# A change to a kernel

A Trainium2 kernel in Tile for eight cores. Each change is traced through the code before it is run; then its result is given, and at the end why.

## The inputs

From the reference program:

~~~python
D_MODEL = 1024
BATCH = 1
SEQ = 1024
DEPTH = 2
GRID_W = 64
CTX_LEN = 256
N_MIXERS = 2
D_FF = 4 * D_MODEL
N_MOD = 6
NORM_EPS = 1e-6
MLA_HEADS = 8
MLA_NOPE = 128
MLA_ROPE = 64
MLA_V = 128
MLA_Q_RANK = 384
MLA_KV_RANK = 256
ROPE_BASE = 10000.0
Q_BLOCK = 128
GLA_HEADS = 4
GLA_DK = D_MODEL // 2 // GLA_HEADS
GLA_DV = D_MODEL // GLA_HEADS
GLA_GATE_RANK = 16
GLA_TAU = 16.0
GLA_CHUNK = 64
kernel_name = 'hybrid_mla_gla_diffusion_trunk'
_drawn_inputs = setup_float32
def setup_float32(seed: int = 0) -> dict:
    key = jax.random.key(0)
    ks = jax.random.split(key, 32)
    D = D_MODEL
    n_a = (DEPTH + N_MIXERS - 1) // N_MIXERS
    n_b = DEPTH // N_MIXERS
    def nrm(k, shape, scale):
        return jax.random.normal(k, shape, jnp.float32) * scale
    return {
        'x': nrm(ks[0], (BATCH, SEQ, D), 1.0),
        'c': nrm(ks[1], (BATCH, D), 1.0),
        'ctx': nrm(ks[2], (BATCH, CTX_LEN, D), 1.0),
        'c_ctx': nrm(ks[3], (D,), 1.0),
        'ada_w': nrm(ks[4], (DEPTH, D, N_MOD * D), 0.5 * D ** -0.5),
        'ada_b': nrm(ks[5], (DEPTH, N_MOD * D), 0.02),
        'norm_g': 1.0 + nrm(ks[6], (DEPTH, 4, D), 0.02),
        'mlp_w1': nrm(ks[7], (DEPTH, D, D_FF), D ** -0.5),
        'mlp_w2': nrm(ks[8], (DEPTH, D_FF, D), D_FF ** -0.5),
        'mla_w_dq': nrm(ks[9], (n_a, D, MLA_Q_RANK), D ** -0.5),
        'mla_g_q': 1.0 + nrm(ks[10], (n_a, MLA_Q_RANK), 0.02),
        'mla_w_uq': nrm(ks[11], (n_a, MLA_Q_RANK, MLA_HEADS * (MLA_NOPE + MLA_ROPE)), MLA_Q_RANK ** -0.5),
        'mla_w_dkv': nrm(ks[12], (n_a, D, MLA_KV_RANK + MLA_ROPE), D ** -0.5),
        'mla_g_kv': 1.0 + nrm(ks[13], (n_a, MLA_KV_RANK), 0.02),
        'mla_w_ukv': nrm(ks[14], (n_a, MLA_KV_RANK, MLA_HEADS * (MLA_NOPE + MLA_V)), MLA_KV_RANK ** -0.5),
        'mla_w_o': nrm(ks[15], (n_a, MLA_HEADS * MLA_V, D), (MLA_HEADS * MLA_V) ** -0.5),
        'gla_w_q': nrm(ks[16], (n_b, D, GLA_HEADS * GLA_DK), D ** -0.5),
        'gla_w_k': nrm(ks[17], (n_b, D, GLA_HEADS * GLA_DK), D ** -0.5),
        'gla_w_v': nrm(ks[18], (n_b, D, GLA_HEADS * GLA_DV), D ** -0.5),
        'gla_w_r': nrm(ks[19], (n_b, D, GLA_HEADS * GLA_DV), D ** -0.5),
        'gla_w_gate1': nrm(ks[20], (n_b, 2, D, GLA_GATE_RANK), D ** -0.5),
        'gla_w_gate2': nrm(ks[21], (n_b, 2, GLA_GATE_RANK, GLA_HEADS * GLA_DK), GLA_GATE_RANK ** -0.5),
        'gla_b_gate': nrm(ks[22], (n_b, 2, GLA_HEADS * GLA_DK), 0.1),
        'gla_g_o': 1.0 + nrm(ks[23], (n_b, GLA_DV), 0.02),
        'gla_w_o': nrm(ks[24], (n_b, GLA_HEADS * GLA_DV, D), (GLA_HEADS * GLA_DV) ** -0.5),
    }
def setup_float32(seed=0):
    import zlib
    import numpy as np
    out = dict(_drawn_inputs(seed))
    spreads = {}
    factors = {'norm_g': 2.887, 'mla_g_q': 8.0, 'mla_g_kv': 6.382, 'gla_b_gate': 3.213, 'gla_g_o': 8.0}
    for name, (base, spread) in spreads.items():
        noise = np.random.default_rng([zlib.crc32(name.encode()), seed]).standard_normal(out[name].shape)
        drawn = base * np.exp(spread * noise) if base else spread * noise
        out[name] = jnp.asarray(drawn.astype(out[name].dtype))
    for name, factor in factors.items():
        out[name] = (out[name] * factor).astype(out[name].dtype)
    return out
def setup_inputs():
    return {k: jnp.asarray(v).astype(jnp.bfloat16) for k, v in setup_float32(0).items()}
~~~

## The kernel

This version passes the check below. Parts that the changes do not touch are left out, as marked.

~~~python
import numpy as np
import ml_dtypes
import concourse.bass as bass
from concourse import mybir
A8 = ("core_a", "core_b", "hbm")
bf = mybir.dt.bfloat16
f32 = mybir.dt.float32
u16 = mybir.dt.uint16
f16 = mybir.dt.float16
AF = mybir.ActivationFunctionType
Op = mybir.AluOpType
AX = mybir.AxisListType
GROUPS = [list(range(8))]
EPS = 1e-6
SC = (128 + 64) ** -0.5
def input_shard_spec():
    return {
        "x": (None, A8, None),
        "ctx": (None, A8, None),
        "ada_w": (None, None, A8),
        "ada_b": (None, A8),
        "mlp_w1": (None, None, A8),
        "mlp_w2": (None, A8, None),
        "mla_w_uq": (None, None, A8),
        "mla_w_ukv": (None, None, A8),
    }
def _consts():
    ident = np.eye(128, dtype=np.float32)
    ones = np.ones((128, 128), np.float32)
    r = np.arange(128)
    dup = (r[:, None] % 64 == r[None, :] % 64).astype(np.float32)
    upper = (r[None, :] >= r[:, None]).astype(np.float32)
    lower = (r[None, :] <= r[:, None]).astype(np.float32)
    sel = np.repeat((r < 64).astype(np.float32)[:, None], 256, axis=1)
    a = np.concatenate([ident, ones, dup, upper, lower], axis=1)
    t = np.arange(1024)
    inv = 10000.0 ** (-np.arange(0, 32, 2, dtype=np.float32) / 32)
    j = np.arange(64)
    pos = np.where((j // 32)[:, None] == 0, (t // 64)[None, :], (t % 64)[None, :]).astype(np.float32)
    ang = pos * inv[j % 16][:, None]
    sgn = np.where((j % 32) // 16 == 0, -1.0, 1.0)[:, None]
    cs = np.concatenate([np.cos(ang), np.sin(ang) * sgn], axis=0)
    cs = np.concatenate([cs, sel], axis=1)
    lt, gt = (r[:, None] < r[None, :]), (r[:, None] > r[None, :])
    blk = (r[:, None] // 32 == r[None, :] // 32)
    mid = (r[:, None] <= 63)
    g = [gt, gt & blk, lt, lt & blk, (~gt).astype(np.float32) - mid, lt.astype(np.float32) - mid]
    sc = [mid, ~mid, np.ones((128, 1)), r[:, None] // 32 == np.arange(4)[None, :]]
    g = np.concatenate([np.asarray(v, np.float32) for v in g + sc], axis=1)
    return a.astype(ml_dtypes.bfloat16), cs.astype(np.float16), np.ascontiguousarray(g).astype(np.float16)
def kernel(tc, ins, outs):
    nc = tc.nc
    V, A, G, T, SP = nc.vector, nc.scalar, nc.gpsimd, nc.tensor, nc.sync
    out = outs[0]
    ca_np, cs_np, cg_np = _consts()
    cg_d = nc.inline_tensor(cg_np, name="const_g")
    ca_d = nc.inline_tensor(ca_np, name="const_a")
    cs_d = nc.inline_tensor(cs_np, name="const_cs")
    SYNC = mybir.DependencyInfo(mybir.DependencyClass.Sync, mybir.DependencyReason.DATA)
    pid = SP.partition_id()
    def load(dst, src, after=None):
        i = SP.dma_start(out=dst, in_=src)
        if after is not None:
            tc.add_manual_dep(i.ins, after.ins.name, SYNC, reason="load order")
        return i
    def xchg(o, i, pat, kind):
        with tc.collective(replica_groups=GROUPS, shared_outs=[o], sems=1) as cc:
            (r,) = cc.sems
            inc = cc.remote_dma_broadcast_einops(o, i, remote_sem=r, **{kind: pat})
            cc.wait_inc(r, inc, acquire=[o])
    def mm(o, pairs):
        n = len(pairs)
        for idx, (l, r) in enumerate(pairs):
            last = T.matmul(o, lhsT=l, rhs=r, start=(idx == 0), stop=(idx == n - 1))
        return last
    with tc.sbuf_pool(name="wts", bufs=1) as W, tc.sbuf_pool(name="act", bufs=1) as P:
        ca = P.tile([128, 640], bf, name="ca")
        vecs = P.tile([128, 128], bf, name="vecs")
        xl = P.tile([128, 1024], bf, name="xl")
        xc = P.tile([32, 1024], bf, name="xc")
        V.memset(vecs[:], 0.0)
        vc0 = P.tile([16, 128], bf, name="vc0")
        SP.dma_start(out=vc0[0:8, :], in_=ins["c"][:, :].rearrange("o (k p) -> (o k) p", p=128))
        SP.dma_start(out=ca[:, 0:256], in_=ca_d[:, 0:256])
        SP.dma_start(out=xl[:], in_=ins["x"][0])
        SP.dma_start(out=xc[:], in_=ins["ctx"][0])
        A.dma_start(out=vc0[8:16, :], in_=ins["c_ctx"][:].rearrange("(k p) -> k p", p=128))
        A.dma_start(out=vecs[16:80, :], in_=ins["norm_g"][:, :, :].rearrange("d n (k p) -> (d n k) p", p=128))
        A.dma_start(out=vecs[80:92, :], in_=ins["ada_b"][:, :].rearrange("d (k p) -> (d k) p", p=128))
        A.dma_start(out=vecs[92:95, :], in_=ins["mla_g_q"][0].rearrange("(k p) -> k p", p=128))
        A.dma_start(out=vecs[95:97, :], in_=ins["mla_g_kv"][0].rearrange("(k p) -> k p", p=128))
        A.dma_start(out=vecs[97:99, :], in_=ins["gla_g_o"][0].rearrange("(k p) -> k p", p=128))
        A.preload_act_table_set("natural_log_exp_and_others")
        ada = [W.tile([128, 8, 1024], bf, name="ada0", tag="w16", bufs=4)]
        def load_ada(t, d, after=None):
            src = ins["ada_w"][d].rearrange("(k p) c -> p k c", p=128)
            for q in range(4):
                load(t[:, 2 * q:2 * q + 2, 0:768], src[:, 2 * q:2 * q + 2, :], after)
        load_ada(ada[0], 0)
        wdkv = W.tile([128, 8, 512], bf, name="wdkv", tag="w8a", bufs=2)
        wdq = W.tile([128, 8, 512], bf, name="wdq", tag="w8a", bufs=2)
        load(wdkv[:, :, 0:320], ins["mla_w_dkv"][0].rearrange("(k p) c -> p k c", p=128))
        csk = P.tile([128, 160], f16, name="csk")
        load(csk[:, 0:128], cs_d[:, bass.ds(pid * 128, 128)])
        load(csk[:, 128:160], cs_d[:, 1024:1056])
        wukv = W.tile([128, 2, 256], bf, name="wukv")
        wuq = W.tile([128, 3, 256], bf, name="wuq")
        idf = P.tile([128, 128], f32, name="idf")
        mgb = P.tile([128, 1024], f16, name="mgb")
        ident, ones, dup = ca[:, 0:128], ca[:, 128:256], ca[:, 256:384]
        eps = P.tile([128, 1], f32, name="eps")
        V.memset(eps[:], EPS)
        epsd = P.tile([128, 1], f32, name="epsd")
        V.memset(epsd[:], EPS / 256.0)
        one = P.tile([128, 1], f32, name="one")
        V.memset(one[:], 1.0)
        c80 = P.tile([128, 1], f32, name="c80")
        V.memset(c80[:], 80.0)
        def swap_cols(t_, base, kk):
            for b in range(4):
                G.tensor_copy(out=t_[:, 0:kk, base + 64 + 16 * b: base + 80 + 16 * b],
                              in_=t_[:, 0:kk, base + 16 * (b ^ 1): base + 16 * (b ^ 1) + 16])
        swap_cols(wdkv, 256, 8)
        V.tensor_copy(out=idf[:], in_=ident)
        xT = P.tile([128, 8, 160], f32, name="xT")
        vT = P.tile([128, 128], f32, name="vT")
        scT = P.tile([128, 8, 2], bf, name="scT")
        hT = P.tile([128, 8, 160], f16, name="hT")
        sq = P.tile([128, 8, 160], bf, name="sq")
        tmp = P.tile([128, 8, 160], f16, name="tmp", tag="yg", bufs=2)
        mods = [None, None]
        def ada_mm(d, adat, psp):
            ps = psp.tile([128, 512], f32, name="b")
            for k in range(8):
                for j in range(6):
                    T.matmul(ps[:, 2 * j:2 * j + 2], lhsT=adat[:, k, j * 128:(j + 1) * 128], rhs=scT[:, k, :],
                             start=(k == 0 and j == 0), stop=(k == 7), skip_group_check=True)
            return ps
        def ada_loc(d, ps):
            mloc = P.tile([128, 6, 2], f32, name=f"mloc{d}")
            ml_i = V.tensor_tensor(out=mloc[:], in0=ps[:, 0:12].rearrange("p (j v) -> p j v", v=2),
                            in1=vT[:, 80 + 6 * d:86 + 6 * d].unsqueeze(2).to_broadcast([128, 6, 2]), op=Op.add)
            return mloc, ml_i
        def make_mod(d, mloc):
            M = P.tile([128, 8, 12], f32, name=f"M{d}")
            xchg(M[:], mloc[:].rearrange("p j v -> p (j v)"), "R p f -> S p R f", "repeat")
            Mv = M[:].rearrange("p r (j v) -> p (r j) v", v=2)
            res = {}
            def g(n):
                o = 16 + d * 32 + n * 8
                return vT[:, o:o + 8].unsqueeze(2).to_broadcast([128, 8, 2])
            for nm, sl, n, add in (("s1", 1, 0, 1.0), ("g1", 2, 1, 0.0), ("s2", 4, 2, 1.0), ("g2", 5, 3, 0.0)):
                t_ = P.tile([128, 8, 2], f32, name=f"{nm}_{d}")
                V.scalar_tensor_tensor(out=t_[:], in0=Mv[:, sl * 8:sl * 8 + 8, :], scalar=add, in1=g(n),
                                       op0=Op.add, op1=Op.mult)
                res[nm] = t_
            res["b1"] = Mv[:, 0:8, :]
            res["b2"] = Mv[:, 24:32, :]
            mods[d] = res
        def rstd_from(psp, sqs, n, inv, dt=f32, div=1.0, fill=None):
            ps = psp.tile([128, 512], f32, name="b")
            lm = mm(ps[:, 0:n], [(ones, s) for s in sqs])
            if fill is not None:
                with tc.issue_after(lm.ins):
                    warm(psp, *fill)
            r = P.tile([128, 512], f32, name="rstd", bufs=2)
            A.activation(out=r[:, 0:n], in_=ps[:, 0:n], func=AF.Ln, scale=inv / (div * div), bias=(eps if div == 1.0 else epsd)[:, 0:1])
            if dt == f32:
                A.activation(out=r[:, 0:n], in_=r[:, 0:n], func=AF.Exp, scale=-0.5)
                return r
            rh = P.tile([128, 160], f16, name="rstdh", bufs=2)
            A.activation(out=rh[:, 0:n], in_=r[:, 0:n], func=AF.Exp, scale=-0.5)
            return rh
        def spread(src, n, mul=1.0):
            t_ = P.tile([128, 8, 160], f16, name="spread", bufs=3)
            G.tensor_scalar(out=t_[:, :, 0:128], in0=src[:, :, 0:1].to_broadcast([128, 8, 128]), scalar1=mul, scalar2=1.0,
                            op0=Op.mult, op1=Op.mult)
            if n > 128:
                G.tensor_scalar(out=t_[:, :, 128:160], in0=src[:, :, 1:2].to_broadcast([128, 8, 32]), scalar1=mul, scalar2=1.0,
                                op0=Op.mult, op1=Op.mult)
            return t_
        def post_part(ys, GB, yg, n):
            for c0, nch, y in ys:
                A.activation(out=sq[:, c0:c0 + nch, 0:n], in_=y, func=AF.Square)
                V.tensor_tensor(out=yg[:, c0:c0 + nch, 0:n], in0=y, in1=GB[:, c0:c0 + nch, 0:n], op=Op.mult)
        def resid(psp, yg, SB, BB, n):
            r = rstd_from(psp, [sq[:, c, 0:n] for c in range(8)], n, 1.0 / 1024, f16, 16.0, (sq[:, 0:512 // n, 0:n], 5))
            sq2 = P.tile([128, 8, 160], bf, name="sq2")
            xs = P.tile([128, 8, 160], f16, name="xs")
            for a, b in ((0, 4), (4, 8)):
# ... lines 191 to 203 left out
        def warm(psp, rhs, n, name="b", bufs=None):
            ps = psp.tile([128, 512], f32, name=name) if bufs is None else psp.tile([128, 512], f32, name=name, bufs=bufs)
            w = 1
            for d_ in rhs.shape[1:]:
                w *= d_
            for _ in range(n):
                T.matmul(ps[:, 0:w], lhsT=ident, rhs=rhs, start=True, stop=True)
        BANKS = [(0, 3), (3, 3), (6, 2)]
        wo = W.tile([128, 8, 1024], bf, name="wo", tag="w16", bufs=4)
        ada1 = W.tile([128, 8, 1024], bf, name="ada1", tag="w16", bufs=4)
        wm0 = W.tile([128, 8192], bf, name="wm0", tag="w16", bufs=4)
        w1 = wm0[:, 0:4096].rearrange("p (k c) -> p k c", k=8)
        w2 = wm0[:, 4096:8192].rearrange("p (k c) -> p k c", k=4)
        orv = P.tile([128, 8, 160], bf, name="orv")
        with tc.sbuf_pool(name="mla", bufs=1, reuse_waits="tile") as MP:
            csq = MP.tile([128, 1280], f16, name="csq")
            qT = MP.tile([128, 1280], f16, name="qT")
            qrT = MP.tile([128, 1280], f16, name="qrT")
            KT = MP.tile([128, 1280], f16, name="KT")
            Vt = MP.tile([128, 10, 128], bf, name="Vt")
            ckr = MP.tile([128, 8, 3, 160], f16, name="ckr")
            cqr = MP.tile([128, 8, 3, 160], f16, name="cqr")
            ckT = MP.tile([128, 3, 160], f16, name="ckT")
            cqT = MP.tile([128, 3, 160], f16, name="cqT")
            with tc.psum_pool(name="psA", bufs=8) as ps:
                pv = ps.tile([128, 1024], bf, name="b")
                T.transpose(pv[:, 0:16], vc0[:], ident[0:16, 0:16])
                cT = P.tile([128, 16], f32, name="cT")
                V.tensor_copy(out=cT[:], in_=pv[:, 0:16])
                sg = MP.tile([128, 16], f32, name="sg")
# ... lines 234 to 239 left out
                pxl = ps.tile([128, 1024], bf, name="b")
                pxc = ps.tile([128, 1024], bf, name="b")
# ... lines 242 to 249 left out
                pv = ps.tile([128, 1024], bf, name="b")
# ... lines 251 to 257 left out
                load(csq[:], cs_d[:, :], mloc0[1])
                with tc.issue_after(mloc0[1].ins):
                    V.tensor_tensor(out=tmp[:], in0=xT[:], in1=r0_[:, 0:160].unsqueeze(1).to_broadcast([128, 8, 160]), op=Op.mult)
                warm(ps, ada[0][:, 7, 0:512], 4)
# ... lines 262 to 264 left out
                for c in range(8):
# ... lines 266 to 270 left out
                    else:
                        A.activation(out=hT[:, c, 128:160], in_=tmp[:, c, 128:160], func=AF.Identity, scale=sc_[:, c, 1:2],
                                     bias=bi_[:, c, 1:2])
                with tc.issue_after(lastg.ins):
                    swap_cols(wuq, 128, 3)
                pk = ps.tile([128, 512], f32, name="b")
                for m in range(3):
                    mm(pk[:, m * 160:(m + 1) * 160], [(wdkv[:, k, m * 128:(m + 1) * 128], hT[:, k, :]) for k in range(8)])
                sqk = MP.tile([128, 3, 160], bf, name="sqk", bufs=2)
                A.activation(out=sqk[:, 0:2, :], in_=pk[:, 0:320].rearrange("p (m t) -> p m t", m=2), func=AF.Square)
                krs = MP.tile([128, 160], f16, name="krs")
                V.tensor_tensor(out=krs[:], in0=pk[:, 320:480], in1=csk[:], op=Op.mult)
                rk = rstd_from(ps, [sqk[:, 0, :], sqk[:, 1, :]], 160, 1.0 / 256)
                pkr = ps.tile([128, 512], f32, name="b")
# ... lines 285 to 288 left out
                V.tensor_copy(out=ckT[:, 2, :], in_=pkr[:, 0:160])
                xchg(ckr[:], ckT[:], "R p m t -> S p R m t", "repeat")
                pq = ps.tile([128, 512], f32, name="b")
                for m in range(3):
                    mm(pq[:, m * 160:(m + 1) * 160], [(wdq[:, k, m * 128:(m + 1) * 128], hT[:, k, :]) for k in range(8)])
                sqq = MP.tile([128, 3, 160], bf, name="sqk", bufs=2)
# ... lines 295 to 299 left out
                warm(ps, cqT[:], 4)
                xchg(cqr[:], cqT[:], "R p m t -> S p R m t", "repeat")
                GB1, SB2, BB2 = spread(mods[0]["g1"][:], 160, 1 / 16), spread(mods[0]["s2"][:], 160), spread(mods[0]["b2"], 160)
                BLK = [(0, lambda t_, k: t_[:, 0:4, k, 0:128], 512), (512, lambda t_, k: t_[:, 4:8, k, 0:128], 512),
                       (1024, lambda t_, k: t_[:, 0:8, k, 128:160], 256)]
                for o0, f, n in BLK:
                    pb = ps.tile([128, 512], f32, name="b")
                    mm(pb[:, 0:n], [(wukv[:, k, 0:128], f(ckr, k)) for k in range(2)])
                    A.copy(out=KT[:, o0:o0 + n], in_=pb[:, 0:n])
                ckc = MP.tile([128, 2, 256], f16, name="ckc")
                for k in range(2):
                    G.tensor_copy(out=ckc[:, k, :].rearrange("p (r t) -> p r t", r=8), in_=ckr[:, :, k, 128:160])
                for j0, j1 in ((0, 4), (4, 8), (8, 10)):
                    pb = ps.tile([128, 512], f32, name="b")
# ... lines 314 to 317 left out
                for o0, f, n in BLK:
                    pb = ps.tile([128, 512], f32, name="b")
                    mm(pb[:, 0:n], [(wuq[:, k, 0:128], f(cqr, k)) for k in range(3)])
                    A.mul(out=qT[:, o0:o0 + n], in_=pb[:, 0:n], mul=SC)
                    pb = ps.tile([128, 512], f32, name="b")
# ... lines 323 to 328 left out
            def load_mlp(d, w1t, w2t, after):
                s1 = ins["mlp_w1"][d].rearrange("(k p) c -> p k c", p=128)
                s2 = ins["mlp_w2"][d].rearrange("(k p) c -> p k c", p=128)
                for q in range(2):
                    load(w1t[:, 4 * q:4 * q + 4, :], s1[:, 4 * q:4 * q + 4, :], after)
                for q in range(2):
                    load(w2t[:, 2 * q:2 * q + 2, :], s2[:, 2 * q:2 * q + 2, :], after)
            load_mlp(0, w1, w2, lastV)
            load_ada(ada1, 1, lastV)
            wk = W.tile([128, 8, 512], bf, name="wk", tag="w8a", bufs=2)
            wq = W.tile([128, 8, 512], bf, name="wq", tag="w8a", bufs=2)
            wv = W.tile([128, 8, 1024], bf, name="wv", tag="w16", bufs=4)
            wr = W.tile([128, 8, 1024], bf, name="wr", tag="w16", bufs=4)
            wgo = W.tile([128, 8, 1024], bf, name="wgo", tag="w16", bufs=4)
            wg1 = W.tile([128, 8, 48], bf, name="wg1")
            cg = W.tile([128, 775], f16, name="cg")
            load(cg[:], cg_d[:, :], lastV)
            wg2 = W.tile([64, 2, 512], bf, name="wg2")
            def load_nm(t_, nm, nq, after):
                src = ins[nm][0].rearrange("(k p) c -> p k c", p=128)
                s = 8 // nq
                for q in range(nq):
                    load(t_[:, s * q:s * q + s, :], src[:, s * q:s * q + s, :], after)
# ... lines 352 to 354 left out
            oT = MP.tile([128, 8, 160], bf, name="oT")
            with tc.psum_pool(name="psB", bufs=1) as ps:
                st_ = {}
                def scores(i):
                    lat = i < 8
                    qs = slice(i * 128, (i + 1) * 128)
                    S = ps.tile([128, 1536], f32, name="S", bufs=2)
# ... lines 362 to 368 left out
                    mx = MP.tile([128, 1], f32, name="mx", bufs=3)
                    V.tensor_reduce(out=mx[:], in_=S[:, 0:nk], axis=AX.X, op=Op.max, negate=True)
                    p = MP.tile([128, 1280], bf, name="p", bufs=3)
                    rs = MP.tile([128, 1], f32, name="rs", bufs=4)
# ... lines 373 to 375 left out
                def transposes(i):
                    p, rs, nj = st_[i]
                    pT = MP.tile([128, 1280], bf, name="pT", bufs=2)
                    for h0 in range(0, nj, 5):
                        h1 = min(nj, h0 + 5)
                        pp = ps.tile([128, 1024], bf, name="pt", bufs=2)
                        for j in range(h0, h1):
                            T.transpose(pp[:, (j - h0) * 128:(j - h0 + 1) * 128], p[:, j * 128:(j + 1) * 128], ident)
                        eng = V.tensor_copy if h0 == 0 else A.copy
                        eng(out=pT[:, h0 * 128:h1 * 128], in_=pp[:, 0:(h1 - h0) * 128])
                    return pT
                def pv_mul(i, pT, po):
                    p, rs, nj = st_[i]
                    ri = MP.tile([128, 1], f32, name="ri", bufs=3)
                    V.reciprocal(out=ri[:], in_=rs[:])
                    mm(po, [(pT[:, j * 128:(j + 1) * 128], Vt[:, (j if nj > 2 else 8 + j), :]) for j in range(nj)])
                    on = MP.tile([128, 128], bf, name="on", bufs=5)
                    A.activation(out=on[:], in_=po, func=AF.Copy, scale=ri[:, 0:1])
                    return on
                def out_t(idx, ons):
                    pot = ps.tile([128, 1024], bf, name="pt", bufs=2)
                    for j, on in enumerate(ons):
                        T.transpose(pot[:, j * 128:(j + 1) * 128], on[:], ident)
                    n = len(ons)
                    pv_ = pot[:, 0:n * 128]
                    if idx[0] >= 8:
                        V.tensor_copy(out=oT[:, :, 128:160], in_=pv_.rearrange("p (r t) -> p r t", r=8))
                    else:
                        V.tensor_copy(out=oT[:, idx[0]:idx[0] + n, 0:128], in_=pv_.rearrange("p (i t) -> p i t", i=n))
# ... lines 405 to 420 left out
                warm(ps, oT[:, 5:8, :], 5, "pt", 2)
            xchg(orv[:], oT[:], "R p S t -> S p R t", "rearrange")
        def mlp_f(BP, d, n, w1t, mid):
            hgt = BP.tile([128, 10240], f16, name="hg", tag="big", bufs=2)
            hg = hgt[:, 0:64 * n].rearrange("p (q r c t) -> p q r c t", q=4, r=8, c=2)
            fT = BP.tile([128, 4, 8, 160], bf, name="fT")
            with tc.collective(replica_groups=GROUPS, shared_outs=[hg[:, q] for q in range(4)], sems=4) as cc:
                incs = [cc.remote_dma_broadcast_einops(hg[:, q], hT[:, 2 * q:2 * q + 2, 0:n], remote_sem=cc.sems[q],
                                                       repeat="R p c t -> S p R c t") for q in range(4)]
                with tc.psum_pool(name=f"psN{d}", bufs=1) as ps:
                    mid(ps)
                    warm(ps, hT[:, 6:8, 0:n], 8, "w", 1)
                with tc.psum_pool(name=f"psM{d}", bufs=8) as ps:
                    pf = [[ps.tile([128, 512], f32, name="b") for m in range(4)] for b in range(2)]
                    for q in range(4):
                        cc.wait_inc(cc.sems[q], incs[q], acquire=[hg[:, q]])
                        for b in range(2):
                            for m in range(4):
# ... lines 439 to 442 left out
                    def act2(o, p, i):
                        w = p.shape[1]
                        rl = BP.tile([128, 512], bf, name="rl", bufs=4)
                        if i % 4 < 3:
                            A.activation(out=rl[:, 0:w], in_=p, func=AF.Relu)
                        else:
                            V.tensor_scalar(out=rl[:, 0:w], in0=p, scalar1=0.0, scalar2=None, op0=Op.max)
                        rv = rl[:, 0:w].rearrange("p (r t) -> p r t", r=o.shape[1])
                        V.tensor_tensor(out=o, in0=rv, in1=rv, op=Op.mult)
# ... lines 452 to 454 left out
                    if n > 128:
                        for m in range(4):
                            pc = ps.tile([128, 512], f32, name="b")
# ... lines 458 to 461 left out
        def mlp_y0(BP, fT, w2t, post):
            yp = BP.tile([128, 10240], bf, name="yp", tag="big", bufs=2)
            yr = BP.tile([128, 10240], bf, name="yr", tag="big", bufs=2)
            def view(t_, c0, nch):
                return t_[:, c0 * 1280:(c0 + nch) * 1280].rearrange("p (s c t) -> p s c t", s=8, c=nch)
            with tc.collective(replica_groups=GROUPS, shared_outs=[view(yr, *g) for g in BANKS], sems=3) as cc, \
                    tc.psum_pool(name="psY0", bufs=8) as ps:
                incs = []
                for gi, (c0, nch) in enumerate(BANKS):
                    yv = view(yp, c0, nch)
                    for c in range(nch):
                        for r0, nr, t0, t1 in ((0, 4, 0, 128), (4, 4, 0, 128), (0, 8, 128, 160)):
                            py = ps.tile([128, 512], f32, name="b")
# ... lines 475 to 479 left out
                            eng(out=yv[:, r0:r0 + nr, c, t0:t1], in_=py[:, 0:w].rearrange("p (r t) -> p r t", r=nr))
                    incs.append(cc.remote_dma_broadcast_einops(view(yr, c0, nch), yv, remote_sem=cc.sems[gi],
                                                               rearrange="R p S c t -> S p R c t"))
                for gi, (c0, nch) in enumerate(BANKS):
                    yv = view(yr, c0, nch)
                    cc.wait_inc(cc.sems[gi], incs[gi], acquire=[yv])
                    pb = ps.tile([128, 512], f32, name="b")
                    mm(pb[:, 0:nch * 160], [(ident, yv[:, r, :, :]) for r in range(8)])
                    post(ps, c0, nch, pb[:, 0:nch * 160].rearrange("p (c t) -> p c t", t=160))
        YB = [(0, 512), (512, 256), (768, 256)]
        def mlp_y1(BP, fT, w2t, post, pre):
            yp = BP.tile([128, 10240], bf, name="yp", tag="big", bufs=2)
            yr = BP.tile([128, 10240], bf, name="yr", tag="big", bufs=2)
            def view(t_, c0, n):
                return t_[:, c0 * 8:(c0 + n) * 8].rearrange("p (s c) -> p s c", s=8)
            with tc.collective(replica_groups=GROUPS, shared_outs=[view(yr, *g) for g in YB], sems=3) as cc, \
                    tc.psum_pool(name="psY1", bufs=8) as ps:
                incs = []
                for gi, (c0, n) in enumerate(YB):
                    yv = view(yp, c0, n)
                    step = 512 // n
                    for s in range(0, 8, step):
                        py = ps.tile([128, 512], f32, name="b")
# ... lines 503 to 505 left out
                        eng(out=yv[:, s:s + step, :], in_=py[:].rearrange("p (s c) -> p s c", s=step))
                    incs.append(cc.remote_dma_broadcast_einops(view(yr, c0, n), yv, remote_sem=cc.sems[gi],
                                                               rearrange="R p S c -> S p R c"))
                pre(ps)
                for gi, (c0, n) in enumerate(YB):
                    yv = view(yr, c0, n)
                    cc.wait_inc(cc.sems[gi], incs[gi], acquire=[yv])
                    pb = ps.tile([128, 512], f32, name="b")
                    mm(pb[:, 0:n], [(ident, yv[:, r, :]) for r in range(8)])
                    post(ps, gi, c0, n, pb[:, 0:n])
        with tc.psum_pool(name="psC", bufs=8) as ps:
            yg = P.tile([128, 8, 160], f16, name="yg", tag="yg", bufs=2)
            for c0, nch in BANKS:
                pb = ps.tile([128, 512], f32, name="b")
# ... lines 520 to 525 left out
        BP = bpool.__enter__()
# ... lines 527 to 538 left out
        yg = P.tile([128, 8, 160], f16, name="yg", tag="yg", bufs=2)
        mlp_y0(BP, fT, w2, lambda ps, c0, nch, pb: post_part([(c0, nch, pb)], GB2, yg, 160))
        with tc.psum_pool(name="psD", bufs=8) as ps:
            resid(ps, yg, SB1, BB1, 160)
        wm1 = W.tile([128, 8192], bf, name="wm1", tag="w16", bufs=4)
# ... lines 544 to 548 left out
        with tc.sbuf_pool(name="gla", bufs=1, reuse_waits="tile") as Q:
            hg33 = Q.tile([64, 160], bf, name="hg33")
            V.memset(hg33[:], 1.0)
            aT = Q.tile([128, 8, 128], bf, name="aT")
            G.memset(aT[:], 0.0)
            ktok = Q.tile([128, 640], bf, name="ktok")
            vl = Q.tile([128, 1024], bf, name="vl")
            vc = Q.tile([128, 256], bf, name="vc")
            qd = Q.tile([128, 512], bf, name="qd")
            kd = Q.tile([128, 512], bf, name="kd")
            Es = Q.tile([128, 2, 16], f32, name="Es")
            qt = Q.tile([128, 8, 128], bf, name="qt")
            kt = Q.tile([128, 8, 128], bf, name="kt")
            Us = [Q.tile([128, 8, 130 + 2 * l], f32, name=f"Us{l}") for l in range(2)]
            Ur = [Q.tile([128, 8, 130 + 2 * l], f32, name=f"Ur{l}") for l in range(2)]
            ss = Q.tile([128, 8, 256], bf, name="ss")
            sr = Q.tile([128, 8, 256], bf, name="sr")
            rc = Q.tile([128, 1024], f32, name="rc")
            rsil = Q.tile([128, 1024], bf, name="rsil")
            with tc.psum_pool(name="psE", bufs=1) as ps:
                def bank():
                    return ps.tile([128, 512], f32, name="b", bufs=4)
                def wide():
                    return ps.tile([128, 1024], f32, name="z", bufs=2)
# ... lines 573 to 575 left out
                A.copy(out=hg33[32:48, :], in_=ph[32:48, 0:160])
                with tc.issue_after(lph.ins):
                    warm(ps, hT[:, 6:8, :], 4, "b", 4)
                hl, hc = (lambda k: hT[:, k, 0:128]), (lambda k: hT[:, k, 128:160])
                g = []
                for d in range(2):
# ... lines 582 to 585 left out
                    za = Q.tile([128, 640], f32, name="za", bufs=2)
# ... lines 587 to 589 left out
                    g_ = Q.tile([128, 640], f16, name=f"g{d}")
                    V.scalar_tensor_tensor(out=g_[:], in0=z[:, 0:640], scalar=0.0, in1=za[:], op0=Op.min, op1=Op.subtract)
                    g.append(g_)
                with tc.issue_after(zlast.ins):
                    pb = bank()
                    mm(pb[:], [(hl(k), wk[:, k, :]) for k in range(8)])
# ... lines 596 to 604 left out
                def v_lat(hh):
                    pb = bank()
                    mm(pb[:], [(hl(k), wv[:, k, hh * 512:(hh + 1) * 512]) for k in range(8)])
                    (V.tensor_copy if hh == 0 else A.copy)(out=vl[:, hh * 512:(hh + 1) * 512], in_=pb[:])
                psc = bank()
                ke = []
                for d in range(2):
# ... lines 612 to 614 left out
                    E = Q.tile([128, 640], bf, name="E", bufs=2)
                    A.activation(out=E[:], in_=z[:, 0:640], func=AF.Exp, scale=1 / 16)
                    k_ = Q.tile([128, 640], bf, name=f"ke{d}")
                    V.tensor_tensor(out=k_[:], in0=ktok[:], in1=E[:], op=Op.mult)
                    ke.append(k_)
                    for h in range(4):
                        mm(psc[:, 16 * d + 3 * h:16 * d + 3 * h + 3], [(g[d][:, h * 128:(h + 1) * 128], cg[:, 768:771])])
                    lastd = mm(psc[:, 16 * d + 12:16 * d + 16], [(g[d][:, 512:640], cg[:, 771:775])])
                v_lat(0)
                A.activation(out=Es[:].rearrange("p d e -> p (d e)"), in_=psc[:, 0:32], func=AF.Exp, scale=1 / 16)
                EsL = Es[:, :, 0:12].rearrange("p d (h e) -> p h d e", e=3)
                EsC = Es[:, :, 12:16].rearrange("p d h -> p h d")
                for v in range(2):
                    G.tensor_copy(out=Us[0][:].rearrange("p (h v) c -> p h v c", v=2)[:, :, v, 128:130], in_=EsC)
                    G.tensor_copy(out=Us[1][:].rearrange("p (h v) c -> p h v c", v=2)[:, :, v, 128:130], in_=EsL[:, :, :, 2])
                    for d in range(2):
                        G.tensor_copy(out=Us[1][:].rearrange("p (h v) c -> p h v c", v=2)[:, :, v, 130 + d:131 + d], in_=EsL[:, :, d, d:d + 1])
                for l in range(2):
                    UV = Us[l][:, :, 0:128].bitcast(bf).rearrange("p (h v) (d c) -> p h d v c", v=2, d=2)
                    for h in range(4):
                        pb = bank()
                        for d in range(2):
                            if l == 0:
                                lu = mm(pb[:, 256 * d:256 * d + 256], [(ke[d][32 * h:32 * h + 32, 512:640], vc[32 * h:32 * h + 32, :])])
                            else:
                                mm(pb[:, 256 * d:256 * d + 256], [(ke[d][:, h * 128:(h + 1) * 128], vl[:, h * 256:(h + 1) * 256])])
                        eng = A.copy if h % 2 else V.tensor_copy
                        eng(out=UV[:, h], in_=pb[:].rearrange("p (d v c) -> p d v c", d=2, v=2))
                    if l == 0:
                        with tc.issue_after(lu.ins):
                            v_lat(1)
                with tc.collective(replica_groups=GROUPS, shared_outs=[Ur[0][:], Ur[1][:]], sems=2) as cc:
                    incs = [cc.remote_dma_broadcast_einops(Ur[l][:], Us[l][:], remote_sem=cc.sems[l], rearrange="R p S f -> S p R f")
                            for l in range(2)]
                    Eb = {}
                    for d in range(2):
                        pb = bank()
                        for h in range(4):
                            mm(pb[:, h * 128:(h + 1) * 128], [(g[d][:, h * 128:(h + 1) * 128], cg[:, 512 + 128 * d:640 + 128 * d])])
                        for sg_ in (1.0, -1.0):
                            e_ = Q.tile([128, 512], bf, name="Eb", bufs=4)
                            A.activation(out=e_[:], in_=pb[:], func=AF.Exp, scale=sg_ / 16)
                            Eb[d, sg_] = e_
                    pr = wide()
                    def r_mm(hh):
                        for e in range(4 * hh, 4 * hh + 4):
                            mm(pr[:, e * 128:(e + 1) * 128], [(wr[:, k, e * 128:(e + 1) * 128], hl(k)) for k in range(8)])
                    def sig(hh):
                        x_ = rc[:, hh * 512:(hh + 1) * 512]
                        A.activation(out=x_, in_=pr[:, hh * 512:(hh + 1) * 512], func=AF.Relu, bias=c80[:, 0:1])
                        A.activation(out=x_, in_=x_, func=AF.Exp, scale=-1.0, bias=c80[:, 0:1])
                        A.activation(out=x_, in_=x_, func=AF.Ln, bias=one[:, 0:1])
                        A.activation(out=x_, in_=x_, func=AF.Exp, scale=-1.0)
                    r_mm(0)
                    sig(0)
                    pb = bank()
                    for m in range(4):
                        mm(pb[:, m * 128:(m + 1) * 128], [(wq[:, k, m * 128:(m + 1) * 128], hl(k)) for k in range(8)])
                    A.mul(out=qd[:], in_=pb[:], mul=128.0 ** -0.5)
                    pb = bank()
                    for m in range(4):
                        mm(pb[:, m * 128:(m + 1) * 128], [(wk[:, k, m * 128:(m + 1) * 128], hl(k)) for k in range(8)])
                    A.copy(out=kd[:], in_=pb[:])
                    r_mm(1)
                    def qk_decay(eng, d):
                        sg_ = 1.0 if d == 0 else -1.0
                        for t_, src, e_ in ((qt, qd, Eb[d, sg_]), (kt, kd, Eb[d, -sg_])):
                            eng.tensor_tensor(out=t_[:, 4 * d:4 * d + 4, :].rearrange("p h t -> p (h t)"), in0=src[:], in1=e_[:], op=Op.mult)
                    st = [None, None]
                    for l in range(2):
                        cc.wait_inc(cc.sems[l], incs[l], acquire=[Ur[l][:]])
                        UV = Ur[l][:, :, 0:128].bitcast(bf).rearrange("p r (d c) -> p r d c", d=2)
                        for i in range(8):
                            for d in range(2):
                                r = i if d == 0 else 7 - i
                                if l == 1:
                                    sd, sc_ = ss[:, r, d * 128:(d + 1) * 128], Ur[1][:, r, 130 + d:131 + d]
                                    if d == 0:
                                        lss = A.activation(out=sd, in_=st[d], func=AF.Copy, scale=sc_)
                                    else:
                                        G.tensor_scalar(out=sd, in0=st[d], scalar1=sc_, scalar2=1.0, op0=Op.mult, op1=Op.mult)
                                    warm(ps, ss[:, r, d * 128:(d + 1) * 128], 2, "b", 4)
                                    if i == 7:
                                        continue
                                elif i == 0:
                                    st[d] = UV[:, r, d, :]
                                    continue
                                sn = Q.tile([128, 128], f32, name=f"st{d}", bufs=8)
                                lst = V.scalar_tensor_tensor(out=sn[:], in0=st[d], scalar=Ur[l][:, r, 128 + d:129 + d],
                                                       in1=UV[:, r, d, :], op0=Op.mult, op1=Op.add)
                                st[d] = sn[:]
                with tc.issue_after(lss.ins):
                    sig(1)
                with tc.issue_after(lst.ins):
                    qk_decay(V, 0)
                    qk_decay(V, 1)
                    for d in range(2):
                        pa = bank()
                        for h in range(4):
                            mm(pa[:, h * 128:(h + 1) * 128], [(kt[:, 4 * d + h, :], qt[:, 4 * d + h, :])])
                        V.copy_predicated(out=aT[:, 4 * d:4 * d + 4, :],
                                          mask=ca[:, 384 + 128 * d:512 + 128 * d].bitcast(u16).unsqueeze(1).to_broadcast([128, 4, 128]),
                                          data=pa[:].rearrange("p (h t) -> p h t", h=4))
                    prv = pr[:].rearrange("p (h v t) -> p v h t", v=2, t=128)
                    for v in range(2):
                        for hh in range(2):
                            V.scalar_tensor_tensor(out=rsil[:].rearrange("p (h v t) -> p v h t", v=2, t=128)[:, v, 2 * hh:2 * hh + 2], in0=prv[:, v, 2 * hh:2 * hh + 2], scalar=vT[:, 97 + v:98 + v],
                                                   in1=rc[:].rearrange("p (h v t) -> p v h t", v=2, t=128)[:, v, 2 * hh:2 * hh + 2], op0=Op.mult, op1=Op.mult)
                po = wide()
                def out_mm(e, l, r, first=False):
                    T.matmul(po[:, e * 128:(e + 1) * 128], lhsT=l, rhs=r, start=first, stop=False, skip_group_check=True)
                for e in range(8):
                    h, vh = e // 2, e % 2
                    lv = vl[:, h * 256 + vh * 128:h * 256 + (vh + 1) * 128]
                    out_mm(e, lv, aT[:, h, :], e % 4 == 0)
                    out_mm(e, lv, aT[:, 4 + h, :])
                warm(ps, aT[:, 0:4, :], 3, "b", 4)
                xchg(sr[:], ss[:], "R p S f -> S p R f", "rearrange")
                sqo = Q.tile([128, 8, 128], bf, name="sqo")
                yv = Q.tile([128, 1024], bf, name="yv")
                ygl = Q.tile([128, 8, 128], bf, name="ygl")
                pn = bank()
                rn = P.tile([128, 512], f32, name="rstd", bufs=2)
                rnh = Q.tile([128, 512], bf, name="rnh")
                for hh in range(2):
                    sl = slice(hh * 512, hh * 512 + 512)
                    for e in range(hh * 4, hh * 4 + 4):
                        out_mm(e, sr[:, e, 0:128], qt[:, e // 2, :])
                        out_mm(e, sr[:, e, 128:256], qt[:, 4 + e // 2, :])
                    A.activation(out=sqo[:, hh * 4:hh * 4 + 4, :].rearrange("p e t -> p (e t)"), in_=po[:, sl], func=AF.Square)
                    V.tensor_tensor(out=yv[:, sl], in0=po[:, sl], in1=rsil[:, sl], op=Op.mult)
                    if hh == 0:
                        warm(ps, sqo[:, 0:4, :], 3, "b", 4)
                    for h in range(2 * hh, 2 * hh + 2):
                        mm(pn[:, h * 128:(h + 1) * 128], [(ones, sqo[:, 2 * h, :]), (ones, sqo[:, 2 * h + 1, :])])
                A.activation(out=rn[:], in_=pn[:], func=AF.Ln, scale=1 / 256, bias=eps[:, 0:1])
                warm(ps, sqo[:, 4:8, :], 3, "b", 4)
                warm(ps, yv[:, 512:1024], 4, "b", 4)
                A.activation(out=rnh[:], in_=rn[:], func=AF.Exp, scale=-0.5)
                for hh in range(2):
                    V.tensor_tensor(out=ygl[:, hh * 4:hh * 4 + 4, :].rearrange("p (h v) t -> p h v t", v=2),
                                    in0=yv[:, hh * 512:hh * 512 + 512].rearrange("p (h v t) -> p h v t", v=2, t=128),
                                    in1=rnh[:, hh * 256:hh * 256 + 256].rearrange("p (h t) -> p h t", h=2).unsqueeze(2).to_broadcast([128, 2, 2, 128]),
                                    op=Op.mult)
                yg = P.tile([128, 8, 160], f16, name="yg", tag="yg", bufs=2)
                for hh in range(2):
                    pb = bank()
                    for m in range(4):
                        c = hh * 4 + m
                        mm(pb[:, m * 128:(m + 1) * 128], [(wgo[:, e, c * 128:(c + 1) * 128], ygl[:, e, :]) for e in range(8)])
                    post_part([(hh * 4, 4, pb[:].rearrange("p (c t) -> p c t", c=4))], GB3, yg, 128)
        with tc.psum_pool(name="psE3", bufs=4) as ps:
            resid(ps, yg, SB3, BB3, 128)
        bpool = tc.sbuf_pool(name="mlp1", bufs=1, reuse_waits="tile")
        BP = bpool.__enter__()
        xtm = BP.tile([128, 1024], f32, name="xtm")
        of = BP.tile([128, 1024], bf, name="of")
        ygt = BP.tile([128, 1024], f32, name="ygt")
        def token_major(ps):
            for hh in range(2):
                pb = ps.tile([128, 512], f32, name="b")
                for m in range(4):
                    T.transpose(pb[:, m * 128:(m + 1) * 128], xT[:, hh * 4 + m, 0:128], idf[:])
                A.copy(out=xtm[:, hh * 512:(hh + 1) * 512], in_=pb[:])
        dgs = BP.tile([128, 8, 128], f16, name="dgs")
        for c in range(8):
            G.tensor_scalar(out=dgs[:, c, :], in0=ident, scalar1=mods[1]["g2"][:, c, 0:1], scalar2=1.0, op0=Op.mult, op1=Op.mult)
        def gain_rows(ps):
            for hh in range(2):
                pb = ps.tile([128, 512], f32, name="b", bufs=4)
                mm(pb[:], [(ones, dgs[:, 4 * hh:4 * hh + 4, :])])
                A.copy(out=mgb[:, hh * 512:(hh + 1) * 512], in_=pb[:])
        fT, _ = mlp_f(BP, 1, 128, w1b, gain_rows)
        s2 = BP.tile([128, 4], f32, name="s2")
        def fin(ps, gi, c0, n, pb):
            sc = BP.tile([128, 512], bf, name="sc", bufs=2)
            A.activation(out=sc[:, 0:n], in_=pb, func=AF.Square, accum_out=s2[:, gi:gi + 1])
            V.tensor_tensor(out=ygt[:, c0:c0 + n], in0=pb, in1=mgb[:, c0:c0 + n], op=Op.mult)
        mlp_y1(BP, fT, w2b, fin, token_major)
        rt = BP.tile([128, 1], f32, name="rt")
        V.reduce_sum(out=rt[:], in_=s2[:, 0:3], axis=AX.X)
        A.activation(out=rt[:], in_=rt[:], func=AF.Ln, scale=1 / 1024, bias=eps[:, 0:1])
        A.activation(out=rt[:], in_=rt[:], func=AF.Exp, scale=-0.5)
        if True:
            for hh in range(2):
                sl = slice(hh * 512, (hh + 1) * 512)
                V.scalar_tensor_tensor(out=of[:, sl], in0=ygt[:, sl], scalar=rt[:, 0:1], in1=xtm[:, sl], op0=Op.mult, op1=Op.add)
            ogt = BP.tile([128, 10240], bf, name="og", tag="big", bufs=2)
            og = ogt[:, 0:8192].rearrange("p (a c) -> p a c", a=8)
            xchg(og, of[:], "R p f -> S p R f", "repeat")
            SP.dma_start(out=out[0].rearrange("(r p) f -> p r f", p=128), in_=og)
        bpool.__exit__(None, None, None)
~~~

## The check

Each version is built for the chip and then run in the instruction-level simulator with its race detector on. The run must end, and the outputs must be finite and agree with the reference within bounds. A version can fail by a data race, a semaphore race, a deadlock, NaN or inf, wrong values, a read of memory that it has not written, or a refusal by the build. The simulator fills memory that was never written with NaN and refuses most reads of bytes that still belong to an earlier tile. Tile gives a tile its slot at its first write; tiles of one tag take their slots in the order in which the code first writes them, while other ready work may be reordered; a deadlock over slots is found when the kernel is built.

## Change 1, to the kernel above

~~~diff
--- before.py
+++ after.py
@@ -2,6 +2,7 @@
 import ml_dtypes
 import concourse.bass as bass
 from concourse import mybir
+from concourse.libnrt import PhysicalAddress, get_dma_mask_from_physical, logical_to_physical_core_id
 A8 = ("core_a", "core_b", "hbm")
 bf = mybir.dt.bfloat16
 f32 = mybir.dt.float32
@@ -801,6 +802,15 @@
                 V.scalar_tensor_tensor(out=of[:, sl], in0=ygt[:, sl], scalar=rt[:, 0:1], in1=xtm[:, sl], op0=Op.mult, op1=Op.add)
             ogt = BP.tile([128, 10240], bf, name="og", tag="big", bufs=2)
             og = ogt[:, 0:8192].rearrange("p (a c) -> p a c", a=8)
-            xchg(og, of[:], "R p f -> S p R f", "repeat")
+            with tc.collective(replica_groups=GROUPS, shared_outs=[og], sems=1) as cc:
+                for arm in tc.SwitchCoreId([mybir.EngineType.Pool]):
+                    rank = arm.logical % 8
+                    cores = [logical_to_physical_core_id(arm.logical - rank + r, arm.node_id_4) for r in range(8)]
+                    to = PhysicalAddress.from_phys(cores[0], node_id=arm.node_id_4)
+                    masks = [get_dma_mask_from_physical(c_, cores[0]) for c_ in cores]
+                    cc.remote_dma(og[:, rank, :], of[:], remote_sem=cc.sems[0], pid=to.pnc, routing_id=to.rid,
+                                  dma_engine_mask=masks[rank])
+                    if rank == 0:
+                        cc.wait_inc(cc.sems[0], sum(bin(m_).count("1") for m_ in masks), acquire=[og])
             SP.dma_start(out=out[0].rearrange("(r p) f -> p r f", p=128), in_=og)
         bpool.__exit__(None, None, None)
~~~

### Trace

1. Hunk 1 imports `PhysicalAddress`, `get_dma_mask_from_physical` and `logical_to_physical_core_id`. Hunk 2 replaces `xchg(og, of[:], "R p f -> S p R f", "repeat")` with a collective on `og`, one semaphore and a `SwitchCoreId` on the Pool engine. Each arm sends `of` to slot `rank` of `og` on the physical core of rank 0. The wait stands under `if rank == 0:`. The store to `out` after it is unchanged. Tag "big" (2 slots), tile `of` and DRAM `out` are touched; no PSUM bank is.

2. Names and shapes. `of` is [128, 1024] bf16. `og[:, rank, :]` is the [128, 1024] slice of [128, 8, 1024], so ranks 0, 3 and 7 land at columns 0, 3072 and 7168 of `ogt`, and 7168 + 1024 = 8192 is inside 10240. Both ends are SBUF and bf16, so the DMA neither casts nor touches PSUM. Every name used in the arm is imported or defined in it.

3. Are the core numbers right? For logical 5, rank is 5, `arm.logical - rank + r` runs 0..7, and `cores[0]` is the same target as in the arms of the seven other cores. For logical 0, rank is 0 and the send goes to itself. The last, logical 7, again aims at `cores[0]`. Eight senders write eight disjoint slices of one core's `og`, so no two writes overlap.

4. Does the semaphore count match? Each sender uses `masks[rank]`, and rank 0 waits for the sum of the set bits over all eight masks. The Trainium skill's DMA page says that each participating engine's last descriptor posts a strongly ordered +1, after that engine's data. If a remote DMA posts one per engine of its mask, the sum is reached only when all eight pieces are down, and no smaller set of arrivals can meet it. How the builder pads the count is not printed; the constant is at least consistent with a per-engine count.

5. Can a peer write rank 0's `og` too early? Tag "big" takes in order `hg` (slot 0), `yr` (slot 1), `yp` (slot 0), `og` (slot 0 again, which `yp` leaves before `yr` leaves slot 1). So `og` follows `yp`, which is local send data of `mlp_y1`. `shared_outs=[og]` still declares the landing area, as in `xchg`, so the collective's ready signalling covers it. `of` is produced by both `V.scalar_tensor_tensor` halves, and the remote DMA names it as its source, so that read is tracked.

6. What does rank 0's store see? `SP.dma_start(out=out[0]..., in_=og)` follows a wait with `acquire=[og]`, so on core 0 all 8 slices have landed before the read. Core 0's result is right.

7. What does the store see on rank 3? The store is outside the switch, so every core runs it over all of `og`. Who writes rank 3's `og`? Its own `cc.remote_dma` carries `pid=to.pnc, routing_id=to.rid`, which is core 0. The seven other senders also aim at core 0. The removed broadcast, "R p f -> S p R f", was the only writer of `og` on ranks 1 to 7, and its wait went with it.

8. So on ranks 1 to 7 the bytes read are slot 0 of "big", last filled by `yp` (10240 columns, of which 8192 are written through `view`), and `ogt` has no landed write there. The `if rank == 0:` also means that no wait precedes the store in those arms. The read is therefore of another tile's bytes on seven of eight cores, on every schedule. If the read were tolerated, stale `yp` values would go to those cores' `out`.

9. Could it be harmless because only core 0's `out` counts? The kernel prints no output sharding, and the whole of `out` is stored by each core. Even if only core 0 were compared, the DMA on ranks 1 to 7 still performs the read, and the check refuses most reads of bytes that still belong to an earlier tile. Left-out lines in `mlp_y1` cannot supply a writer of `og`, which is created after it.

10. Ranking: addresses, count and core 0's data hold up. The fault certain on every schedule is the final store on ranks 1 to 7 reading `og` that nothing fills. The forecast is a refusal of that read, with wrong values on those cores as the weaker alternative; a pass remains possible if those reads are tolerated and only core 0's output is compared.

Verdict before the run: it reads memory that it has not written, or goes out of bounds (chance of passing: 27 in 100).

### Result

The version read memory that it had not written, or went out of bounds.

~~~text
concourse.bass_interp.WorkerFailure: Worker process crashed during simulation: 2 (exit code 1), 3 (exit code 1), 4 (exit code 1), 5 (exit code 1), 6 (exit code 1), 7 (exit code 1), 8 (exit code 1)
Worker 2 raised RuntimeError: Attempt to read data for sbuf tensor og_2734 (id: 263) accessed memory that's potentially conflicting with
- yp_2538 (line 492, id: 257)
(The other workers' errors are in this exception's `raised`, and on stderr.)
~~~

## Trying a fix

Steps 7 and 8 found it. Workers 2 to 8 are ranks 1 to 7; `og_2734` is the tile their final store reads, and `yp_2538` (line 492) is `mlp_y1`'s earlier occupant of that "big" slot. The store must run only where the pieces land, so it belongs in rank 0's arm.

~~~diff
--- before.py
+++ after.py
@@ -813,4 +813,4 @@
                     if rank == 0:
                         cc.wait_inc(cc.sems[0], sum(bin(m_).count("1") for m_ in masks), acquire=[og])
-            SP.dma_start(out=out[0].rearrange("(r p) f -> p r f", p=128), in_=og)
+                        G.dma_start(out=out[0].rearrange("(r p) f -> p r f", p=128), in_=og)
         bpool.__exit__(None, None, None)
~~~

Ranks 1 to 7 no longer read `og`; rank 0's store is in the Pool arm and waits for its acquired count. The gather to one core stays. The main risk is that `out` on ranks 1 to 7 is now unwritten, which fails if the check compares every core's copy. The per-engine count of `remote_dma`, which the first run may have hidden, is a smaller risk. Chance of passing: 50 in 100.

The patched version passed the check.

The pass confirms that rank 0 receives and stores a right result, and that the check does not need `out` from ranks 1 to 7. The patch cures the fault and keeps the sends to one core. It gives up those ranks' copies of `out` and issues the store from Pool instead of SP. The run accepts the count over `masks` in the simulator only; the patched version was not run on a chip.

## Why change 1 failed

The deciding rule, that most reads of bytes still belonging to an earlier tile are refused, this store's among them, comes from the check. The kernel's code holds no such test: without that rule, seven cores would store stale `yp` values into their `out`. Before the change, the `"repeat"` push filled all of `og` on every core, and its wait with `acquire=[o]` protected the store. `cc.wait_inc` executes nothing by itself here; no wait can supply data that is never sent.

The trace in hindsight. The forecast was right. Step 7 decided it, and step 8 named the former tile. Step 8's "no wait precedes the store in those arms" is false: it puts the store in the arms, whereas the failing version has it after the join, where a dependent waits for the largest count over the arms. This does not change the fault. Step 4's doubt about the count is settled for the simulator: the patched version keeps the same sum over `masks`. Step 9's doubt is partly settled: the patched version stores from rank 0 alone and agrees with the reference. Step 5 rested on assumed ready signalling; the passing run reported no race there.

To carry over. When an all-to-all push is replaced by sends to one core, check that every later read of the landing tile either runs only on that core or reads bytes that something else has written through that same tile on the other cores.
